# A change to a kernel

A Trainium2 kernel in Tile. Each change is traced through the code before it is run; then its result is given, and at the end why.

## The inputs

From the reference program:

~~~python
D_MODEL = 1024
BATCH = 1
SEQ = 2048
DEPTH = 1
MEM_LEN = 256
RMS_EPS = 1e-6
RW_HEADS = 8
RW_HEAD_DIM = 64
RW_WIDTH = RW_HEADS * RW_HEAD_DIM
DECAY_LORA = 64
AAA_LORA = 64
LNX_EPS = 64e-5
L2_EPS = 1e-12
SW_HEADS = 8
SW_KV_HEADS = 2
SW_GROUP = SW_HEADS // SW_KV_HEADS
SW_HEAD_DIM = 64
SW_WIDTH = SW_HEADS * SW_HEAD_DIM
SW_KV_WIDTH = SW_KV_HEADS * SW_HEAD_DIM
WINDOW = 128
BLOCK = 128
ROPE_THETA = 10000.0
NEG_INF = -1e30
X_HEADS = 4
X_HEAD_DIM = 128
X_WIDTH = X_HEADS * X_HEAD_DIM
N_BRANCHES = 3
IN_SPLITS = (RW_WIDTH, RW_WIDTH, RW_WIDTH, DECAY_LORA, AAA_LORA, RW_WIDTH,
             SW_WIDTH, SW_KV_WIDTH, SW_KV_WIDTH, SW_WIDTH,
             X_WIDTH, X_WIDTH,
             N_BRANCHES * D_MODEL)
IN_WIDTH = sum(IN_SPLITS)
kernel_name = 'hybrid_rwkv7_swa_sink_memxattn_gated'
~~~

The reference program's inputs, by name, type and shape:

~~~text
x: float32 [1, 2048, 1024]
mem: float32 [1, 256, 1024]
positions: int32 [1, 2048]
norm_g: float32 [1, 1024]
mem_norm_g: float32 [1, 1024]
w_in: float32 [1, 1024, 7552]
mu_rkv: float32 [1, 3, 512]
mu_wa: float32 [1, 2, 64]
w0: float32 [1, 512]
w2: float32 [1, 64, 512]
a0: float32 [1, 512]
a2: float32 [1, 64, 512]
k_k: float32 [1, 512]
k_a: float32 [1, 512]
r_k: float32 [1, 8, 64]
lnx_g: float32 [1, 512]
lnx_b: float32 [1, 512]
q_norm_g: float32 [1, 64]
k_norm_g: float32 [1, 64]
sinks: float32 [1, 8]
xq_norm_g: float32 [1, 128]
xk_norm_g: float32 [1, 128]
w_mem_kv: float32 [1, 1024, 1024]
w_proj_a: float32 [1, 512, 1024]
w_proj_b: float32 [1, 512, 1024]
w_proj_c: float32 [1, 512, 1024]
w_out: float32 [1, 1024, 1024]
~~~

## The kernel

This version passes the check below. Parts that the changes do not touch are left out, as marked.

~~~python
import math
from contextlib import ExitStack
import numpy as np
import concourse.bass as bass
import concourse.tile as tile
from concourse import mybir
F32 = mybir.dt.float32
F32R = mybir.dt.float32r
BF16 = mybir.dt.bfloat16
I32 = mybir.dt.int32
AF = mybir.ActivationFunctionType
ALU = mybir.AluOpType
AX = mybir.AxisListType
PSUM = bass.MemoryType.PSUM
T, D, M = 2048, 1024, 256
# ... lines 16 to 21 stand in the diff
DEC = 0.5 * math.exp(-0.5)
B_R, B_K, B_V, B_WA, B_ZA, B_Q, B_SK, B_SV, B_ZB, B_XQ, B_ZC, B_G = 0, 4, 8, 12, 13, 17, 21, 22, 23, 27, 31, 35
PV = {}
_n = 0
for _name, _w in (("norm_g", 8), ("mem_norm_g", 8), ("mu_r", 4), ("mu_k", 4), ("mu_v", 4), ("mu_wa", 1),
                  ("w0", 4), ("a0", 4), ("k_k", 4), ("k_a", 4), ("r_k", 4), ("lnx_g", 4), ("lnx_b", 4),
                  ("q_g", 1), ("k_g", 1), ("xq_g", 1), ("xk_g", 1)):
    PV[_name] = (_n, _w)
    _n += _w
NPV = _n
LAT = {"PE": 200, "DVE": 45, "ACT": 35, "POOL": 80, "SP": 30}
NAMES = {mybir.EngineType.PE: "PE", mybir.EngineType.DVE: "DVE", mybir.EngineType.Activation: "ACT",
         mybir.EngineType.Pool: "POOL", mybir.EngineType.SP: "SP"}
class Step:
    def __init__(self, ins, masks):
        self.ins, self.eng = ins, NAMES[ins.engine]
# ... lines 38 to 44 stand in the diff
        return isinstance(self.ins, mybir.InstDMA)
    @staticmethod
    def region(ap, masks):
        t, dims = ap.tensor, tuple(tuple(d) for d in ap.ap)
        if not hasattr(t, "source_name"):
            return None
        if t._space != bass.MemoryType.SB:
            return t.name, 1, 1, dims, t._space == PSUM, ap.dtype
        row = math.prod(list(t.shape)[1:])
        key = dims, ap.offset, row
        if key not in masks:
            p, f = divmod(ap.offset, row)
            m = 1 << f
            for st, n in reversed(dims[1:]):
                if st:
                    m = sum(m << st * i for i in range(n)) if st * n < 4096 else -1
            masks[key] = sum(1 << q for q in range(p // 32, (p + dims[0][1] - 1) // 32 + 1)), m
        return (t.name, *masks[key], dims, False, ap.dtype)
    def n(self, r):
        return math.prod(d[1] for d in r[3][1:])
    def cost_PE(self):
        out, mov, w = self.writes[0], *self.reads[:2]
        n = self.n(out)
# ... lines 68 to 89 stand in the diff
        two = len(self.reads) > 1
        self.dur = (1300 if n > 256 else 900 if n > 64 else 450 + 150 * n) if two else 180 + 0.8 * n
        self.busy = self.dur + 80
    def cost_SP(self):
        self.dur, self.busy = 2200, 420
def steps(instructions, manual, ahead=1000):
    out, masks, seen, byname, opener = [], {}, {}, {}, {}
    for ins in instructions:
        if isinstance(ins, mybir.BassTilePoolBoundary):
            continue
        s = Step(ins, masks)
        for rs, w in ((s.reads, False), (s.writes, True)):
            for name, parts, words, _, psum, _ in rs:
                s.before |= {q for q, w2, p2, m2 in seen.get(name, ()) if (w or w2 or psum) and q is not s and p2 & parts and m2 & words}
        for name, parts, words, *_ in s.reads:
            seen.setdefault(name, []).append((s, False, parts, words))
        for name, parts, words, *_ in s.writes:
            old = seen.setdefault(name, [])
            old[:] = [x for x in old if x[0] is s or x[2] & ~parts or x[3] & ~words] + [(s, True, parts, words)]
        s.before |= {byname[x] for x in manual.get(ins.name, ())}
        s.before |= {opener.setdefault(r[0], s) for r in s.writes + s.reads} - {s}
        for b in s.before:
            b.after.append(s)
        byname[ins.name] = s
        s.rank = len(out)
        if any(r[0].startswith("whl") and (s.bytes or r[5] == F32R) for r in s.writes):
            s.rank = max(s.rank - ahead, min(s.rank, 15))
        if s.eng != "PE" and any(r[4] for r in s.reads):
            s.rank -= 600
        if s.eng == "DVE" and s.writes and s.writes[0][0].startswith(("ibc", "Yi")):
            s.rank += 500
        out.append(s)
    return out
class Tag:
    def __init__(self, bufs):
        self.free, self.queue = [None] * bufs, []
def lay_out(tc, todo):
    metas = {tag: meta.bufs for p in tc.info.pools if p.space != bass.MemoryType.DRAM for tag, meta in p.tag_meta.items()}
    source = {t.name: t.source_name for t in tc.info.tiles}
# ... lines 129 to 134 stand in the diff
            if source[r[0]] in tags and r[0] not in opened:
                opened.add(r[0])
                s.opens.append(r[0])
                tags[source[r[0]]].queue.append(r[0])
    left = {name: len(u) for name, u in users.items()}
    heads = {tag: 0 for tag in tags}
    clock = {e: 0.0 for e in NAMES.values()}
    ready, parked = {e: {} for e in clock}, set()
    orders = {e: [] for e in clock}
    missing = {s: len(s.before) for s in todo}
    def seen_by(s, b):
        if b.eng == s.eng:
# ... lines 147 to 153 stand in the diff
                return None
# ... lines 155 to 160 stand in the diff
        if at is None:
            parked.add(s)
            ready[s.eng].pop(s, None)
        else:
            parked.discard(s)
            ready[s.eng][s] = max([at] + [seen_by(s, b) for b in s.before])
    last = {name: {} for name in users}
    for s in todo:
        if not missing[s]:
            offer(s)
    tile, fp32, wires = (128, 128), False, 0
    for _ in todo:
        best = None
        for e, rs in ready.items():
            if rs:
                at = max(clock[e], min(rs.values()))
                if best is None or at < best[0]:
                    best = at, e
        at, e = best
# ... lines 180 to 186 stand in the diff
            if s.dense and fp32:
                clock[e] += 95
            elif s.tile != tile and s.tile[1] < 128:
                clock[e] += 49
            tile, fp32 = s.tile, not s.dense
        else:
            clock[e] = at + s.busy
        s.end = at + s.dur
        if s.bytes:
            wires = s.end = max(wires, s.end) + s.bytes / 330
        del ready[e][s]
        orders[e].append(s)
        again = set()
        for name in s.opens:
# ... lines 201 to 203 left out
            again.add(tag)
        for name in {r[0] for r in s.reads + s.writes}:
            if e not in last[name] or last[name][e].end < s.end:
                last[name][e] = s
            left[name] -= 1
            if not left[name] and source[name] in tags:
                tags[source[name]].free.append(name)
                again.add(source[name])
        for a in s.after:
            missing[a] -= 1
            if not missing[a]:
                offer(a)
        if again:
# ... lines 217 to 224 stand in the diff
            tc.add_manual_dep(b.ins, a.ins.name, how, reason="order")
def build(tc, A, nsb=4):
    nc = tc.nc
    es = ExitStack()
    V, S, G, PE = nc.vector, nc.scalar, nc.gpsimd, nc.tensor
    def pool(name, bufs, **kw):
# ... lines 231 to 237 stand in the diff
    gp_ = pool("gp", NG)
    bp = pool("bp", 1)
    cp = pool("cp", 1)
    xp = pool("xp", 1)
    def g2(dt=F32, shape=(128, TB)):
        return gp_.tile(list(shape), dt, name="g2")
    ps = pool("ps", 1, space=PSUM)
    def mm_ps():
        return ps.tile([128, 512], F32, name="mm", bufs=2)
    def rw_ps():
        return ps.tile([128, 512], F32, name="rw", bufs=2)
    def s_ps():
        return ps.tile([128, 512], F32, name="as_", bufs=2)
    def o_ps():
        return ps.tile([128, 512], F32, name="oo", bufs=1)
    manual = {}
    def behind(later, earlier, done=False):
        manual.setdefault(later.ins.name, []).append(earlier.ins.name)
        tc.add_manual_dep(later.ins, earlier.ins.name, mybir.DependencyInfo(
            mybir.DependencyClass.Sync if done else mybir.DependencyClass.NoSync, mybir.DependencyReason.DATA), reason="order")
    def const(name, shape, src=None):
        t = (bp if name == "ident" else fp if name == "eye32" else cp).tile(shape, F32, name="c_" + name)
        nc.sync.dma_start(t, A[name] if src is None else src)
# ... lines 261 to 266 left out
    ident = const("ident", [128, 128])
# ... lines 268 to 274 left out
                xt = g2() if h else rp.tile([128, TB], F32, name="rt", bufs=NRT)
# ... lines 276 to 278 left out
    bones = const("bones", [128, 2])
# ... lines 280 to 283 left out
    def pcol(name, i=0):
        o, w = PV[name]
        return pv[:, o + i:o + i + 1]
# ... lines 287 to 295 left out
    def dcol(name, i=0):
        return dv[:, DV[name][0] + i:DV[name][0] + i + 1]
# ... lines 298 to 309 left out
    def rpow(out, in_, add, scale=1.0):
# ... lines 311 to 316 left out
    dp = pool("dp", 1, space=bass.MemoryType.DRAM)
    kept = {}
    def wblock(src, key=None):
        w = wp.tile([128, 2, 512], F32R, name="whl")
        if key in kept:
            nc.sync.dma_start(w.bitcast(F32), kept[key])
            return w[:, 0], w[:, 1]
        raw = wp.tile([128, 512], F32, name="whl")
        nc.sync.dma_start(raw, src)
        S.activation(w[:, 0], raw, AF.Copy)
        V.tensor_tensor(w[:, 1], raw, w[:, 0].bitcast(F32), op=ALU.subtract)
        if key is not None and nsb > 1:
            kept[key] = dp.tile([128, 2, 512], F32, name=f"k{len(kept)}")
            nc.sync.dma_start(kept[key], w.bitcast(F32))
        return w[:, 0], w[:, 1]
    def wtiles(src, k, key=None):
        for b in range(2):
            hi, lo = (t.rearrange("p (k c) -> p k c", k=k // 2) for t in wblock(src[:, b * 512:(b + 1) * 512], key and key + (b,)))
# ... lines 335 to 342 left out
    def norm_T(src_rows, ntile, g, hi, lo, ahead=None):
# ... lines 344 to 352 left out
        for h in range(0, ntile, 2):
            xs = ahead[h // 2] if ahead else load(h)
            for i, xt in zip((h, h + 1), xs):
                for u in range(2):
                    sq = rp.tile([128, 512], BF16, name="ibc", bufs=2)
                    if ahead and u:
                        V.tensor_tensor_reduce(sq, xt[u], xt[u], 1.0, 0.0, ALU.mult, ALU.add, ss[:, i, u:u + 1])
                    else:
                        S.activation(sq, xt[u], AF.Square, accum_out=ss[:, i, u:u + 1])
            V.tensor_tensor(rs[:, h:h + 2], ss[:, h:h + 2, 0], ss[:, h:h + 2, 1], op=ALU.add)
            rpow(rs[:, h:h + 2], rs[:, h:h + 2], EPS, 1.0 / D)
            for i, xt in zip((h, h + 1), xs):
                for u in range(2):
                    V.tensor_scalar(xt[u], xt[u], rs[:, i:i + 1], None, op0=ALU.mult)
            for k in range(0, 8, 2):
                pt = (s_ps if ahead and k % 4 else rw_ps)().rearrange("p (k t) -> p k t", k=2)
                for kk in range(2):
                    for i, xt in enumerate(xs):
                        PE.transpose(pt[:, kk, i * 128:(i + 1) * 128], xt[k // 4][:, (k + kk) % 4 * 128:(k + kk) % 4 * 128 + 128], ident)
                for kk in range(2):
                    o = slice(h * 128, (h + 2) * 128)
                    a, b = (t[(k + kk) // 2][:, (k + kk) % 2, o] if isinstance(t, list) else t[:, k + kk, o] for t in (hi, lo))
                    S.activation(a, pt[:, kk, :256], AF.Copy, scale=g[:, k + kk:k + kk + 1])
                    V.scalar_tensor_tensor(b, pt[:, kk, :256], g[:, k + kk:k + kk + 1], a.bitcast(F32), op0=ALU.mult, op1=ALU.subtract)
    def proj(blk, hT, n=TB):
        o = mm_ps()
        gemm3(o[:, :n], [(w, (hT[0][:, k, :n], hT[1][:, k, :n])) for k, w in enumerate(wtiles(A["w_in"][blk], 8, ("in", blk)))])
        return o
    def tok_stat(sq, nh, ntile, out):
# ... lines 382 to 387 stand in the diff
        w = 128 // nh
        rep = tmp()[:, :ntile * 128]
        V.tensor_copy(rep.rearrange("p (a b) -> p a b", b=w), st[:, :ntile * nh].unsqueeze(2).to_broadcast([128, ntile * nh, w]))
        for i in range(ntile):
            PE.transpose(out[:, i * 128:(i + 1) * 128], rep[:, i * 128:(i + 1) * 128], ident)
    cosT = bp.tile([128, TB], F32, name="cosT")
    sinT = bp.tile([128, TB], F32, name="sinT")
    def rope_tables(b):
        TWO_PI = 2 * math.pi
        parts, rest = [], TWO_PI
        for _ in range(3):
            m, e = math.frexp(rest)
            q = math.ldexp(math.floor(m * 512), e - 9)
            parts.append(q)
            rest -= q
        parts.append(float(np.float32(rest)))
        if True:
            o = slice(b * TB, (b + 1) * TB)
            pi = g2(I32)
            nc.sync.dma_start(pi, A["positions"][:, o].to_broadcast([128, TB]))
            an = g2()
            V.tensor_copy(an, pi)
            V.tensor_scalar(an, an, ropec[:, 0:1], None, op0=ALU.mult)
            ni = g2(I32)
# ... lines 412 to 414 left out
            for c in parts:
                V.scalar_tensor_tensor(an, nf, -c, an, op0=ALU.mult, op1=ALU.add)
            nj = g2(I32)
            V.tensor_scalar(nj, an, 1.0 / TWO_PI, None, op0=ALU.mult)
            V.tensor_copy(nf, nj)
            for c in parts:
                V.scalar_tensor_tensor(an, nf, -c, an, op0=ALU.mult, op1=ALU.add)
            V.tensor_scalar(an, an, math.pi, -math.pi, op0=ALU.min, op1=ALU.max)
            S.activation(nf, an, AF.Sin)
            V.tensor_scalar(sinT, nf, ropec[:, 1:2], None, op0=ALU.mult)
            S.activation(nf, an, AF.Sin, scale=0.5)
            V.tensor_tensor(nf, nf, nf, op=ALU.mult)
            V.tensor_scalar(cosT, nf, -2.0, 1.0, op0=ALU.mult, op1=ALU.add)
    HALVES = [(i + 16) % 32 for i in range(32)]
    def rope(out, u):
        sh = g2()
        V.stream_shuffle(sh, u, HALVES)
        V.tensor_tensor(u, u, cosT, op=ALU.mult)
        V.tensor_tensor(sh, sh, sinT, op=ALU.mult)
        V.tensor_tensor(out, u, sh, op=ALU.add)
    Kd = [dp.tile([128, 2, M], F32, name=f"mk{h}") for h in range(4)]
    Vd = dp.tile([128, 2, 512], F32, name="mv")
    def hT_tiles():
        return (hp.tile([128, 8, TB], F32R, name="hH"), hp.tile([128, 8, TB], F32R, name="hL"))
    def mem_norm():
# ... lines 440 to 445 stand in the diff
            o = mm_ps()[:, :M]
            gemm3(o, [(w, (mT[0][k], mT[1][k])) for k, w in enumerate(wtiles(A["w_mk"][h], 8))])
            sq = g2()[:, :M]
            S.activation(sq, o, AF.Square)
            kg = g2()[:, :M]
            S.activation(kg, o, AF.Copy, scale=dcol("xg"))
            kgs[h] = sq, kg
        def stats(h):
            st = s_ps()
            tok_stat(kgs[h][0], 1, 2, st)
            rs = xp.tile([128, 8], F32, name="st8", bufs=2)
# ... lines 457 to 459 left out
        def scaled(h):
# ... lines 461 to 464 left out
            km = rp.tile([128, 2, M], F32R, name="km", bufs=2)
            S.activation(km[:, 0], kg, AF.Copy)
            V.tensor_tensor(km[:, 1], kg, km[:, 0].bitcast(F32), op=ALU.subtract)
            nc.sync.dma_start(Kd[h], km.bitcast(F32))
        o = [o_ps(), s_ps()]
        for h in range(6):
# ... lines 471 to 480 left out
            for k in range(4 * h - 16, 4 * h - 12):
                wh, wl = wblock(A["w_mv"][k])
# ... lines 483 to 493 left out
    G.memset(carry[0], 0.0)
    Sst = bp.tile([128, 4, 64], F32, name="Sst")
    G.memset(Sst, 0.0)
    Pt = cp.tile([128, NC_, 65], F32, name="Pt")
    G.memset(Pt, 1.0)
    def chunks(t):
        return t.rearrange("p (c t) -> p c t", t=C)
    def shift(o, blk, mu, omu, sb, tag, bufs=1):
        t = rp.tile([128, TB], F32, name=tag, bufs=bufs)
        S.activation(t, o, AF.Copy, scale=omu)
        V.scalar_tensor_tensor(t[:, 1:], o[:, :TB - 1], mu, t[:, 1:], op0=ALU.mult, op1=ALU.add)
        V.scalar_tensor_tensor(t[:, 0:1], carry[sb % 2][:, blk:blk + 1], mu, t[:, 0:1], op0=ALU.mult, op1=ALU.add)
        V.tensor_copy(carry[1 - sb % 2][:, blk:blk + 1], o[:, TB - 1:TB])
        return t
    def tmp(tag="rt", bufs=NRT):
        return rp.tile([128, TB], F32, name=tag, bufs=bufs)
    EV, OD = slice(0, 64), slice(64, 128)
    pend = []
    def rwkv_prep(p, i, Z, sb, hT, lwla, group):
        def big(name):
            if not i:
                return rp.tile([128, NC_, 128], F32, name=name)
            t = wp.tile([128, NC_, 128], F32, name="whl")
            G.memset(t[:, 0, 0:1], 0.0)
# ... lines 518 to 532 stand in the diff
        S.activation(ta, pa, AF.Tanh, scale=0.5, bias=dcol("ha0", p))
        V.tensor_scalar(th, th, 1.0, None, op0=ALU.add)
        cum = tmp()
        V.tensor_tensor_scan(cum, smask, th, 0.0, ALU.mult, ALU.add)
        S.activation(Pt[:, :, 1:], chunks(cum), AF.Exp, scale=-DEC)
        Pl = xp.tile([128, NC_], F32, name="Pl", bufs=4)
        S.activation(Pl, Pt[:, :, C], AF.Copy)
        iP = tmp()
        S.activation(iP, cum, AF.Exp, scale=DEC)
        while pend:
# ... lines 543 to 545 left out
        S.activation(sq, k, AF.Square, scale=pcol("k_k", p))
        st = rw_ps()
        tok_stat(sq, 2, 4, st)
        rs = xp.tile([128, 8], F32, name="st8", bufs=2)
        V.tensor_scalar(rs, st[:, :8], 1e-24, None, op0=ALU.max)
        V.reciprocal(rs, rs)
        rs2 = rw_ps()
        bcast_T(rs2, rs, 2, 4)
        kkh = tmp()
        V.tensor_scalar(kkh, k, dcol("hk_k", p), None, op0=ALU.mult)
        t1 = tmp()
        V.tensor_tensor(chunks(t1), chunks(kkh), Pt[:, :, :C], op=ALU.mult)
        for Q, h in ((QE, EV), (QO, OD)):
            V.scalar_tensor_tensor(Q[h, :, :C], chunks(t1)[h], -2.0, chunks(rs2)[h], op0=ALU.mult, op1=ALU.mult)
        t2 = tmp()
        V.scalar_tensor_tensor(t2, ta, 1.0, kkh, op0=ALU.add, op1=ALU.mult)
        for s, h in ((0, EV), (1, OD)):
            V.tensor_tensor(bk[h, :, s], chunks(t2)[h], chunks(iP)[h], op=ALU.mult)
        f = tmp()
        S.activation(f, ta, AF.Identity, scale=dcol("hk_a", p), bias=dcol("ohk_a", p))
        V.tensor_tensor(k, k, f, op=ALU.mult)
        for s, h in ((1, EV), (0, OD)):
            V.tensor_tensor(bk[h, :, s], chunks(k)[h], chunks(iP)[h], op=ALU.mult)
        rpj = proj(B_R + p, hT)
# ... lines 570 to 577 stand in the diff
            for c in range(4):
                for (Q, h, oh), g in zip(two, gs):
                    PE.matmul(g[:, c], BK[h, c0 + c], Q[h, c0 + c], start=True, stop=True)
            for (Q, h, oh), g in zip(two, gs):
                V.tensor_tensor(AB[h, c0:c0 + 4], g[h], gmask[h].unsqueeze(1).to_broadcast([64, 4, 128]), op=ALU.mult)
                V.tensor_tensor(Q[oh, c0:c0 + 4], g[oh], gmask[oh].unsqueeze(1).to_broadcast([64, 4, 128]), op=ALU.mult)
        Nc = rp.tile([128, NC_, 32], F32, name="Nc")
        for q in range(4):
            qs = slice(32 * q, 32 * q + 32)
            S.activation(Nc[qs], AB[qs, :, 32 * (q % 2):32 * (q % 2) + 32], AF.Copy)
        yield 6.862
        Y = rp.tile([128, NC_, 32], F32, name="Yi")
        V.tensor_copy(Y, eye32.unsqueeze(1).to_broadcast([128, NC_, 32]))
        for s in range(31):
            n = 31 - s
            bc = rp.tile([128, NC_, 32], F32, name="ibc", bufs=2)
            V.stream_shuffle(bc[:, :, :n], Nc[:, :, s + 1:], [s] * 32)
            V.tensor_tensor(bc[:, :, :n], bc[:, :, :n], Y[:, :, s:s + 1].to_broadcast([128, NC_, n]), op=ALU.mult)
            V.tensor_tensor(Y[:, :, s + 1:], Y[:, :, s + 1:], bc[:, :, :n], op=ALU.add)
        yield 18.909
        X = rp.tile([128, NC_, 32], F32, name="ibc", bufs=2)
        V.transpose(X.rearrange("p a b -> p (a b)"), Y.rearrange("p a b -> p (a b)"))
        for q in range(4):
            qs = slice(32 * q, 32 * q + 32)
# ... lines 602 to 613 stand in the diff
        halves = [(slice(b, b + 32), slice(b + 32, b + 64)) for b in (0, 64)]
        for c in range(NC_):
            for u, l in halves:
# ... lines 617 to 628 stand in the diff
        Zc = Z[:, i].rearrange("p e (c o) v -> p e c o v", o=2)
        for o, h in enumerate((EV, OD)):
            S.activation(Zc[OD, 0, :, o], pv_[h, :, 0], AF.Copy)
            S.activation(Zc[EV, 1, :, o], pv_[h, :, 1], AF.Copy)
        for c in range(NC_):
            for u, l in halves:
                PE.matmul(po[u, c], R[l, c], Y[l, c], start=True, stop=True)
        for u, l in halves:
            S.activation(AB[u, :, 32:64], po[u, :NC_], AF.Copy)
# ... lines 638 to 644 stand in the diff
        HH = [(i, e, h, g) for i, g in enumerate(group) for e, h in ((0, EV), (1, OD))]
        ycs = []
        def burst(ms, prev=None, after=()):
            for m in ms:
                for u in after:
                    behind(m, u, True)
                if prev:
                    behind(m, prev)
                after, prev = (), m
            return prev
        def yslot(i, c, e):
            return yps[OD if (c + e) % 2 else EV, i, c % per // 2, e]
        def from_u(c):
            return [PE.matmul(yslot(i, c, e), g[2][h, c, C:], Z[h, i, e, c], start=False, stop=i == n - 1 and c % per == per - 1) for i, e, h, g in HH]
        upds = []
        for c in range(NC_):
            if c % per == 0:
                yps = ps.tile([128, n, per // 2, 2, C], F32, name="yps", bufs=1)
            pw = rw_ps()[:, :n * C].rearrange("p (i t) -> p i t", i=n)
            prev = burst([PE.matmul(pw[h, i], g[1][e][:, c, :C], Z[:, i, e, c], start=True, stop=True) for i, e, h, g in HH], None, upds)
            burst([PE.matmul(yslot(i, c, e), g[1][e][:, c, C:], Z[:, i, e, c], start=i == 0 and c % per == 0, stop=False) for i, e, h, g in HH], prev)
            W = rp.tile([128, n, C], F32, name="W", bufs=1)
            V.tensor_copy(W, pw)
            SP = rp.tile([128, n, C], F32, name="SP", bufs=1)
            for i, e, h, g in HH:
                S.activation(SP[h, i], Z[h, i, e, c], AF.Copy, scale=g[4][h, c:c + 1])
            pu = rw_ps()[:, :n * C].rearrange("p (i t) -> p i t", i=n)
            prev = burst([PE.matmul(pu[h, i], g[2][h, c, :C], W[h, i], start=True, stop=True) for i, e, h, g in HH])
            if c % per:
# ... lines 674 to 682 stand in the diff
                burst(from_u(c), prev, upds[:1])
                mean = xp.tile([128, 8], F32, name="st8", bufs=2)
                V.tensor_reduce(mean, yps.rearrange("p i t e v -> p (i t e) v"), axis=AX.X, op=ALU.add)
                V.tensor_scalar(mean, mean, 1.0 / C, None, op0=ALU.mult)
                for i in range(n):
                    if c < per:
                        ycs.append(tmp())
                    V.tensor_tensor(chunks(ycs[i])[:, c // per * per:(c // per + 1) * per], yps[:, i].rearrange("p t e v -> p (t e) v"),
                                    mean[:, i * per:(i + 1) * per].unsqueeze(2).to_broadcast([128, per, C]), op=ALU.subtract)
        for (p, _, _, _, _, yt), yc in zip(group, ycs):
            ysq = tmp()
            S.activation(ysq, yc, AF.Square)
            var = xp.tile([128, 8], F32, name="var", bufs=2)
            V.tensor_reduce(var, chunks(ysq), axis=AX.X, op=ALU.add)
            rpow(var, var, 64e-5, 1.0 / C)
            z = silu2(B_ZA + p, hT)
            def rest(p=p, yt=yt, yc=yc, var=var, z=z):
                V.tensor_tensor(chunks(yc), chunks(yc), var.unsqueeze(2).to_broadcast([128, NC_, C]), op=ALU.mult)
                pt = rw_ps()
                for i in range(4):
                    PE.transpose(pt[:, i * 128:(i + 1) * 128], yc[:, i * 128:(i + 1) * 128], ident)
                yn = tmp()
                S.activation(yn[EV], pt[EV], AF.Identity, scale=dcol("hlnx_g", p)[EV], bias=dcol("hlnx_b", p)[EV])
                yo, po_ = (t.rearrange("p (i a t) -> p i a t", a=2, t=C) for t in (yn[OD], pt[OD]))
# ... lines 707 to 716 left out
        S.activation(t, o, AF.Tanh, scale=0.5)
        V.scalar_tensor_tensor(t, t, 1.0, o, op0=ALU.add, op1=ALU.mult)
# ... lines 719 to 723 left out
        V.tensor_tensor(b, y, a.bitcast(F32), op=ALU.subtract)
        yh.append(a)
        yl.append(b)
    def cross_head(h, sb, hT, yh, yl):
# ... lines 728 to 734 left out
        V.tensor_tensor(ql, o, qh.bitcast(F32), op=ALU.subtract)
# ... lines 736 to 745 left out
        for t2 in range(2):
            sp = s_ps().rearrange("p (a m) -> p a m", a=2)
            for i in range(2):
                tk = slice((2 * t2 + i) * 128, (2 * t2 + i + 1) * 128)
# ... lines 750 to 779 left out
        V.tensor_tensor(z, oo, z, op=ALU.mult)
# ... lines 781 to 795 left out
        S.activation(kg, kp, AF.Copy, scale=pcol("k_g"))
# ... lines 797 to 804 left out
        V.tensor_tensor(kg, kg, bc, op=ALU.mult)
# ... lines 806 to 824 left out
        S.activation(qg, qp, AF.Copy, scale=pcol("q_g"))
# ... lines 826 to 866 left out
        V.tensor_scalar(dn, dn, 2.0, None, op0=ALU.mult)
# ... lines 868 to 886 left out
        V.tensor_tensor(z, ops_, z, op=ALU.mult)
# ... lines 888 to 892 left out
        S.activation(t, gp, AF.Tanh, scale=0.5)
        return t
    def merge(i, yh, yl, accs, hT, first=False, orange=range(8), gates=None):
        for o in orange:
            yield 3.718
            w = [t.rearrange("p (k c) -> p k c", k=4) for t in wblock(A["w_proj"][i, o], ("proj", i, o))]
# ... lines 899 to 901 left out
            if first:
                acc = mp.tile([128, TB], F32, name="mB")
                V.scalar_tensor_tensor(acc, g, 1.0, pp, op0=ALU.add, op1=ALU.mult)
                accs.append(acc)
            else:
                V.scalar_tensor_tensor(g, g, 1.0, pp, op0=ALU.add, op1=ALU.mult)
                V.tensor_tensor(accs[o], accs[o], g, op=ALU.add)
    def output(sb, accs):
        mh, ml = [], []
        for o in range(8):
            a = g2(F32R)
            S.activation(a, accs[o], AF.Copy)
            b = mp.tile([128, TB], F32R, name="mB")
            V.tensor_tensor(b, accs[o], a.bitcast(F32), op=ALU.subtract)
            mh.append(a)
# ... lines 917 to 930 stand in the diff
                V.scalar_tensor_tensor(xr, op[tt], 0.5, xr, op0=ALU.mult, op1=ALU.add)
                nc.scalar.dma_start(A["out"][rows, n * 512:(n + 1) * 512], xr)
    def masks():
        for t, n in ((gmask, "gmask"), (amask, "amask")):
            full = g2()[:, :t.shape[1]]
            nc.sync.dma_start(full, A[n])
            G.tensor_copy(t, full)
    def x_norm(sb):
        t = hT_tiles()
        norm_T(lambda i: A["x"][sb * TB + i * 128:sb * TB + (i + 1) * 128, :], 4, pcols("norm_g"), *t, ahead=None if sb else x0)
# ... lines 941 to 953 stand in the diff
        def stream_r():
            n = 2 if sb else 1
            for p0 in range(0, 4, n):
                group, Z = [], rp.tile([128, 2, 2, NC_, C], F32, name="Z")
                for p in range(p0, p0 + n):
                    yield from rwkv_prep(p, p - p0, Z, sb, hT, lwla, group)
                yield from rwkv_chain(group, Z, hT, yas)
            while pend:
                pend.pop(0)()
            yield 0.412
        def stream_f():
            for h in range(4):
                yield from cross_head(h, sb, hT, *yc_)
            rope_tables(sb)
            yield from swa_kv(sb, hT)
            yield 6.938
            for j in range(4):
                yield from weave(swa_pair(j, sb, hT, *yb), merge(2, *yc_, accs, hT, first=True, orange=(2 * j, 2 * j + 1)))
            yield from merge(1, *yb, accs, hT)
            for o in range(8):
                gates.append(gate(0, o, hT))
# ... lines 975 to 979 left out
        for _ in weave(stream_r(), slower(stream_f(), 1.531)):
# ... lines 981 to 983 left out
        for _ in merge(0, *ya, accs, hT, gates=gates):
# ... lines 985 to 994 left out
        live.sort(key=lambda x: x[:2])
# ... lines 996 to 1006 left out
def perm64():
    return np.concatenate([np.r_[0:16], np.r_[32:48], np.r_[16:32], np.r_[48:64]])
def host(inputs):
    f = np.float32
    g = {k: np.asarray(v)[0] if k not in ("x", "mem", "positions") else np.asarray(v) for k, v in inputs.items()}
    pm = perm64()
    w = g["w_in"]
    cols = np.arange(w.shape[1])
    for base, n in ((2176, 8), (2688, 2)):
        cols[base:base + 64 * n] = (base + 64 * np.arange(n)[:, None] + pm[None, :]).ravel()
    w = w[:, cols]
    A = {}
    A["w_in"] = w.reshape(8, 128, 59, 128).transpose(2, 1, 0, 3).reshape(59, 128, 1024)
    A["w_proj"] = np.stack([g["w_proj_" + b].reshape(4, 128, 8, 128).transpose(2, 1, 0, 3).reshape(8, 128, 512) for b in "abc"])
    A["w_out"] = g["w_out"].reshape(8, 128, 2, 512).transpose(2, 0, 1, 3)
    A["w_mk"] = g["w_mem_kv"][:, :512].reshape(8, 128, 4, 128).transpose(2, 1, 0, 3).reshape(4, 128, 1024)
    A["w_mv"] = g["w_mem_kv"][:, 512:].reshape(8, 128, 512)
    A["x"] = g["x"][0]
    A["mem"] = g["mem"][0]
    A["positions"] = g["positions"]
    pvs = {"norm_g": g["norm_g"], "mem_norm_g": g["mem_norm_g"], "mu_r": g["mu_rkv"][0], "mu_k": g["mu_rkv"][1],
           "mu_v": g["mu_rkv"][2], "mu_wa": g["mu_wa"].reshape(-1), "w0": g["w0"], "a0": g["a0"], "k_k": g["k_k"],
           "k_a": g["k_a"], "r_k": g["r_k"].reshape(-1), "lnx_g": g["lnx_g"], "lnx_b": g["lnx_b"],
           "q_g": np.tile(g["q_norm_g"][pm], 2), "k_g": np.tile(g["k_norm_g"][pm], 2),
# ... lines 1031 to 1037 stand in the diff
    kj = np.arange(256)[None, :]
    A["amask"] = np.where((kj > pI) & (kj <= pI + 128), 0.0, -1e30).astype(f)
    A["bones"] = (pI // 64 == np.arange(2)[None, :]).astype(f)
    A["eye32"] = (pI % 32 == np.arange(32)[None, :]).astype(f)
    ch = pm[np.arange(128) % 64]
    inv = INV[ch % 32]
    A["ropec"] = np.stack([inv, np.where(ch < 32, -1.0, 1.0).astype(f)], axis=1)
    return {k: np.ascontiguousarray(v) for k, v in A.items()}
INV = (10000.0 ** (-np.arange(32) / 32)).astype(np.float32)
# ... lines 1047 to 1053 stand in the diff
        A[n] = nc.dram_tensor("in_" + n, a.shape, mybir.dt.from_np(a.dtype), kind="ExternalInput").ap()
    A["out"] = nc.dram_tensor("out_0", (T, D), F32, kind="ExternalOutput").ap()
    with tile.TileContext(nc) as tc:
        build(tc, A)
    r = run_bass_kernel_spmd(nc, [arrays], core_ids=[0])
    return r.results[0]["out_0"].reshape(1, T, D)
~~~

## The check

Each version is built for the chip and then run in the instruction-level simulator with its race detector on. The run must end, and the outputs must be finite and agree with the reference within bounds. A version can fail by a data race, a semaphore race, a deadlock, NaN or inf, wrong values, a read of memory that it has not written, or a refusal by the build. The simulator fills memory that was never written with NaN and refuses most reads of bytes that still belong to an earlier tile. Tile gives a tile its slot at its first write; tiles of one tag take their slots in the order in which the code first writes them, while other ready work may be reordered; a deadlock over slots is found when the kernel is built. The race detector takes semaphore waits and drains, with what follows from them, as order. Queue order serves between TensorE's matmuls and transposes, except in the row-tile case below; on another engine it does not order a compute instruction's write after an earlier compute instruction's read, whatever the distance. It also counts as data races, when nothing orders them, two engines on one PSUM bank and 32-partition quadrant, reads included; two matmuls from different row tiles of one tiling mode into one bank and quadrant; and two Pool instructions in which different Q7 cores both read or both write the same 16 partitions, the cores being counted from each operand's start partition. A wait on an engine's compute instruction covers its earlier compute instructions. Most reads of SBUF or PSUM bytes last written under another tensor's name are refused, padding included.

## Change 1, to the kernel above

~~~diff
--- before.py
+++ after.py
@@ -16,6 +16,8 @@
 TB = 512
 NG = 12
 NRT = 6
+PASSES = 4
+RING = 10
 C = 64
 NC_ = TB // C
 EPS = 1e-6
@@ -38,7 +40,7 @@
         self.reads, self.writes = ([self.region(a.bass_ap, masks) for a in aps if getattr(a, "bass_ap", None) is not None]
                                    for aps in (ins.ins, ins.outs))
         self.reads, self.writes = ([r for r in l if r] for l in (self.reads, self.writes))
-        self.before, self.after, self.opens, self.end = set(), [], [], None
+        self.before, self.after, self.opens, self.end, self.held = set(), [], [], None, set()
         self.bytes = 512 * self.n((self.writes + self.reads)[0]) if self.is_dma() else 0
         getattr(self, "cost_" + ("SP" if self.bytes else self.eng))()
     def is_dma(self):
@@ -68,22 +70,26 @@
         self.tile = tuple(128 if r[3][0][1] > 64 else 64 if r[3][0][1] > 32 else 32 for r in (mov, out))
         self.dense = mov[5] == F32R
         if self.dense:
-            self.busy = 14 + 0.424 * n
+            self.busy = max(110, 13.5 + 0.417 * n)
         elif self.ins.is_transpose:
-            self.busy = 108 if self.tile[0] == 128 else 55
+            self.busy = 109 if self.tile[0] == 128 else 63
         elif self.tile[1] == 128:
-            self.busy = 223 + max(0, n - 128) * 1.7 if self.tile[0] == 128 else 175 + max(0, n - 128) * 0.9
+            self.busy = 223 + max(0, n - 128) * 1.7
         else:
-            self.busy = max(58, 0.86 * n)
+            self.busy = max(58, 0.86 * n) if self.tile[1] > 32 else 34
         self.dur = max(270, self.busy + 160)
     def cost_ACT(self):
         r = self.reads[0]
-        self.dur = (170 if r[4] else 206) + 0.83 * self.n(r) + 90 * (len(self.reads) - 1 + len(self.writes) - 1)
+        self.dur = (170 if r[4] else 206) + 0.83 * self.n(r) + 90 * max(0, len(self.reads) - 1)
+        if self.ins.func == AF.Sin:
+            self.dur += 1300
         self.busy = self.dur - 85
     def cost_DVE(self):
         r, two = self.reads[0] if self.reads else self.writes[0], sum(self.n(x) > 1 for x in self.reads) > 1
         slow = two or r[4] or type(self.ins).__name__ not in ("InstTensorScalarPtr", "InstTensorCopy", "InstMemset")
         self.dur = 155 + (1.05 if slow else 0.53) * self.n(r) + 30 * (len(self.reads) - 1)
+        if getattr(self.ins, "is_tensor_tensor_scan", False):
+            self.dur = 150 + 2.1 * self.n(r)
         self.busy = max(60, self.dur - 85)
     def cost_POOL(self):
         n = self.n(self.writes[0])
@@ -129,6 +135,7 @@
     tags = {tag: Tag(b) for tag, b in metas.items()}
     users, opened = {}, set()
     for s in todo:
+        s.opens, s.held = [], set()
         for name in {r[0] for r in s.reads + s.writes}:
             users.setdefault(name, []).append(s)
         for r in s.writes:
@@ -147,7 +154,7 @@
             return 0 if s.eng == "PE" else b.end + 30
         return b.end + LAT[s.eng]
     def room(s):
-        at = 0.0
+        at, s.held = 0.0, set()
         for name in s.opens:
             t = tags[source[name]]
             if t.queue[heads[source[name]]] != name or not t.free:
@@ -155,6 +162,7 @@
             old = t.free[0]
             if old:
                 at = max([at] + [seen_by(s, b) for b in last[old].values()])
+                s.held = s.held | set(last[old].values())
         return at
     def offer(s):
         at = room(s)
@@ -180,7 +188,7 @@
         can = [s for s, t in ready[e].items() if t <= at]
         s = min(can, key=lambda s: s.rank)
         if e == "PE":
-            s = min(can, key=lambda s: (s.dense, fp32 and s.tile != tile, s.rank))
+            s = min(can, key=lambda s: (fp32 and s.tile != tile, s.rank))
             if s.tile != tile:
                 at += 95
             clock[e] = at + s.busy
@@ -217,8 +225,38 @@
             for a in [a for rs in (parked, *ready.values()) for a in rs if any(source[n] in again for n in a.opens)]:
                 offer(a)
     return orders
+def latest(orders):
+    due = {}
+    for l in orders.values():
+        for s in l:
+            due[s] = float("inf")
+    final = max(s.end for s in due)
+    following = {}
+    for l in orders.values():
+        for a, b in zip(l, l[1:]):
+            following[a] = b
+    back = {}
+    for s in due:
+        for b in s.before | s.held:
+            back.setdefault(b, []).append(s)
+    for s in sorted(due, key=lambda s: -(s.end - s.dur)):
+        t = final - s.dur
+        if s in following and s.eng == "PE":
+            t = min(t, due[following[s]] - max(s.busy, following[s].end - following[s].dur - (s.end - s.dur) if s.eng == "PE" and False else s.busy))
+        for a in back.get(s, ()):
+            t = min(t, due[a] - s.dur - (0 if a.eng == s.eng == "PE" else 30 if a.eng == s.eng else LAT[a.eng]))
+        due[s] = t
+    return due
 def order(tc, manual):
-    orders = lay_out(tc, steps(list(tc.nc.cur_bb.bb.instructions), manual))
+    todo = steps(list(tc.nc.cur_bb.bb.instructions), manual)
+    tries = []
+    for _ in range(PASSES):
+        orders = lay_out(tc, todo)
+        tries.append((max(s.end for l in orders.values() for s in l), len(tries), orders))
+        due = latest(orders)
+        for s in todo:
+            s.rank = due[s]
+    orders = min(tries, key=lambda t: t[:2])[2]
     how = mybir.DependencyInfo(mybir.DependencyClass.NoSync, mybir.DependencyReason.DATA)
     for l in orders.values():
         for a, b in zip(l, l[1:]):
@@ -231,7 +269,7 @@
         return es.enter_context(tc.tile_pool(name=name, bufs=bufs, **kw))
     fp = pool("fp", 1)
     hp = pool("hp", 1)
-    wp = pool("wp", 8)
+    wp = pool("wp", RING)
     rp = pool("rp", 1)
     yp = pool("yp", 4)
     mp = pool("mp", 9)
@@ -382,6 +420,8 @@
         rhs = bones if nh == 2 else ones1
         for i in range(ntile):
             PE.matmul(out[:, i * nh:(i + 1) * nh], sq[:, i * 128:(i + 1) * 128], rhs, start=True, stop=True)
+    bones2 = cp.tile([128, 128], F32R, name="bones2")
+    V.tensor_copy(bones2.rearrange("p (a b) -> p a b", b=64), bones.unsqueeze(2).to_broadcast([128, 2, 64]))
     ones1 = cp.tile([128, 1], F32, name="ones1")
     V.memset(ones1, 1.0)
     def bcast_T(out, st, nh, ntile):
@@ -440,6 +480,24 @@
         m4 = [[mp.tile([128, 2, M], F32R, name="mB") for _ in range(4)] for _ in range(2)]
         norm_T(None, 2, pcols("mem_norm_g"), *m4, ahead=[mem0])
         return [[t[k // 2][:, k % 2] for k in range(8)] for t in m4]
+    LRd = dp.tile([128, 4, 512], F32, name="lr")
+    def low_rank():
+        for i, h, l in ((0, EV, OD), (1, OD, EV)):
+            raw, hi, lo = g2(), g2(F32R), g2(F32R)
+            nc.sync.dma_start(raw, A["w2a2"][i])
+            S.activation(hi, raw, AF.Copy)
+            G.memset(lo[l].bitcast(F32), 0.0)
+            V.tensor_tensor(lo[h], raw[h], hi[h].bitcast(F32), op=ALU.subtract)
+            for u, t in ((0, hi), (1, lo)):
+                nc.sync.dma_start(LRd[:, 2 * i + u], t.bitcast(F32))
+    def low_split(t):
+        out = []
+        for h, l in ((EV, OD), (OD, EV)):
+            x = rp.tile([128, TB], F32R, name="lr%d" % len(out))
+            S.activation(x[h], t[h], AF.Copy)
+            V.tensor_tensor(x[l], t[h], x[h].bitcast(F32), op=ALU.subtract)
+            out.append(x)
+        return out
     def mem_kv(mT):
         kgs, sts = {}, {}
         def keys(h):
@@ -518,15 +576,14 @@
             return t
         QE, QO, AB, BK = (big(n) for n in ("QE", "QO", "AB", "BK"))
         bk = BK.rearrange("p c (s t) -> p c s t", t=C)
-        bkT = BK.rearrange("p c f -> p (c f)").rearrange("p (e c t) -> p e c t", e=2, t=C)
         kp = proj(B_K + p, hT)
         k = shift(kp, B_K + p, pcol("mu_k", p), dcol("omu_k", p), sb, "rk_")
-        w2a2 = xp.tile([128, 128], F32, name="rep", bufs=2)
-        nc.sync.dma_start(w2a2, A["w2a2"][:, p * 128:(p + 1) * 128])
-        pw = rw_ps()
-        PE.matmul(pw, w2a2[EV], lwla[EV], start=True, stop=True)
-        pa = rw_ps()
-        PE.matmul(pa, w2a2[OD], lwla[OD], start=True, stop=True)
+        w4 = xp.tile([128, 4, 128], F32R, name="w4", bufs=2)
+        nc.sync.dma_start(w4.bitcast(F32), LRd[:, :, p * 128:(p + 1) * 128])
+        pw, pa = rw_ps(), rw_ps()
+        for d, o in enumerate((pw, pa)):
+            for u in range(2):
+                PE.matmul(o, w4[:, 2 * d + u], lwla[d], start=u == 0, stop=u == 1)
         th = tmp()
         S.activation(th, pw, AF.Tanh, scale=0.5, bias=dcol("hw0", p))
         ta = tmp()
@@ -570,8 +627,16 @@
         r = shift(rpj, B_R + p, pcol("mu_r", p), dcol("omu_r", p), sb, "rr_")
         for Q, h in ((QE, EV), (QO, OD)):
             V.tensor_tensor(Q[h, :, C:], chunks(r)[h], Pt[h, :, 1:], op=ALU.mult)
-        V.tensor_tensor(r, r, k, op=ALU.mult)
+        V.scalar_tensor_tensor(r, r, dcol("hr_k", p), k, op0=ALU.mult, op1=ALU.mult)
+        rkh, rkl = (rp.tile([128, TB], F32R, name="rt", bufs=NRT) for _ in range(2))
+        S.activation(rkh, r, AF.Copy)
+        V.tensor_tensor(rkl, r, rkh.bitcast(F32), op=ALU.subtract)
         yield 12
+        pb = rw_ps()
+        PE.matmul(pb, bones2, rkh, start=True, stop=False)
+        PE.matmul(pb, bones2, rkl, start=False, stop=True)
+        yt = yp.tile([128, TB], F32, name="ya")
+        S.activation(yt, pb, AF.Copy)
         for c0 in range(0, NC_, 4):
             two = ((QE, EV, OD), (QO, OD, EV))
             gs = [rw_ps().rearrange("p (c t) -> p c t", c=4) for _ in two]
@@ -602,12 +667,11 @@
             S.activation(AB[qs, :, 32 * (q % 2):32 * (q % 2) + 32], Y[qs], AF.Copy)
         vp = proj(B_V + p, hT)
         v = shift(vp, B_V + p, pcol("mu_v", p), dcol("omu_v", p), sb, "rk_")
-        pks = [chunks(rw_ps()) for _ in range(2)]
+        pks = [rw_ps().rearrange("p (c t) -> p c t", c=4) for _ in range(2)]
         for c in range(NC_):
-            for pk, h in zip(pks, (EV, OD)):
-                PE.transpose(pk[:, c], BK[h, c], ident[h, h])
-        for e in range(2):
-            S.activation(bkT[:, e], pks[e], AF.Copy)
+            PE.transpose(pks[c // 4][:, c % 4], BK[:, c], ident)
+        for k in range(2):
+            S.activation(BK[:, 4 * k:4 * k + 4], pks[k], AF.Copy)
         R = rp.tile([128, NC_, 32], F32, name="ibc", bufs=2)
         pr = rw_ps().rearrange("p (c t) -> p c t", t=32)
         po = pr[:, NC_:]
@@ -617,12 +681,7 @@
                 PE.matmul(pr[l, c], AB[u, c, 32:64], X[u, c], start=True, stop=True)
         for u, l in halves:
             V.tensor_copy(R[l], pr[l, :NC_])
-        pb = rw_ps()
-        rkb = xp.tile([128, 2, 64], F32, name="rep", bufs=2)
-        V.tensor_scalar(rkb, bones.unsqueeze(2).to_broadcast([128, 2, 64]), dcol("hr_k", p), None, op0=ALU.mult)
-        PE.matmul(pb, rkb.rearrange("p a b -> p (a b)"), r, start=True, stop=True)
-        yt = yp.tile([128, TB], F32, name="ya")
-        V.tensor_tensor(yt, pb, v, op=ALU.mult)
+        V.tensor_tensor(yt, yt, v, op=ALU.mult)
         pv_ = rw_ps().rearrange("p (c e v) -> p c e v", c=NC_ // 2, e=2)
         for c in range(NC_ // 2):
             PE.transpose(pv_[:, c].rearrange("p e v -> p (e v)"), v[:, 2 * c * C:2 * (c + 1) * C], ident)
@@ -638,7 +697,7 @@
         yield 2.967
         for e, h in ((0, EV), (1, OD)):
             S.activation(Z[h, i, e, 0], Sst[h, p], AF.Copy)
-        group.append((p, (QE, QO), AB, bkT, Pl, yt))
+        group.append((p, (QE, QO), AB, BK, Pl, yt))
     def rwkv_chain(group, Z, hT, yas):
         n = len(group)
         per = NC_ // n
@@ -674,9 +733,9 @@
                 prev = burst(from_u(c - 1), prev)
             V.tensor_copy(Z[EV, :n, 0, c], pu[EV])
             upd = V.tensor_copy(Z[OD, :n, 1, c], pu[OD])
-            pS = rw_ps()[:, :n * C].rearrange("p (i t) -> p i t", i=n)
-            prev = burst([PE.matmul(pS[h, i], g[3][:, e, c], Z[:, i, e, c], start=True, stop=True) for i, e, h, g in HH], prev, [upd])
-            upds = [V.scalar_tensor_tensor(Sst[h, g[0]] if c == NC_ - 1 else Z[h, i, e, c + 1], pS[h, i], g[4][h, c:c + 1], SP[h, i], op0=ALU.mult, op1=ALU.add)
+            pS = rw_ps()[:, :n * 2 * C].rearrange("p (i e t) -> p i e t", i=n, e=2)
+            prev = burst([PE.matmul(pS[:, i], g[3][:, c], Z[:, i, :, c], start=True, stop=True) for i, g in enumerate(group)], prev, [upd])
+            upds = [V.scalar_tensor_tensor(Sst[h, g[0]] if c == NC_ - 1 else Z[h, i, e, c + 1], pS[h, i, e], g[4][h, c:c + 1], SP[h, i], op0=ALU.mult, op1=ALU.add)
                     for i, e, h, g in HH]
             yield 4.247
             if c % per == per - 1:
@@ -917,14 +976,20 @@
             ml.append(b)
         for n in range(2):
             op = [mm_ps(), s_ps(), mm_ps(), s_ps()]
-            for k in range(8):
-                wh, wl = wblock(A["w_out"][n, k], ("out", n, k))
+            last = n == 1 and sb == nsb - 1
+            ws = [wblock(A["w_out"][n, k], ("out", n, k)) for k in range(8)] if last else None
+            def add(k, tt, wh, wl):
+                tk = slice(tt * 128, (tt + 1) * 128)
+                PE.matmul(op[tt], mh[k][:, tk], wh, start=k == 0, stop=False)
+                PE.matmul(op[tt], mh[k][:, tk], wl, start=False, stop=False)
+                PE.matmul(op[tt], ml[k][:, tk], wh, start=False, stop=k == 7)
+            for k in range(0 if last else 8):
+                w = wblock(A["w_out"][n, k], ("out", n, k))
                 for tt in range(4):
-                    tk = slice(tt * 128, (tt + 1) * 128)
-                    PE.matmul(op[tt], mh[k][:, tk], wh, start=k == 0, stop=False)
-                    PE.matmul(op[tt], mh[k][:, tk], wl, start=False, stop=False)
-                    PE.matmul(op[tt], ml[k][:, tk], wh, start=False, stop=k == 7)
+                    add(k, tt, *w)
             for tt in range(4):
+                for k in range(8 if last else 0):
+                    add(k, tt, *ws[k])
                 rows = slice(sb * TB + tt * 128, sb * TB + (tt + 1) * 128)
                 xr = g2()
                 nc.scalar.dma_start(xr, A["x"][rows, n * 512:(n + 1) * 512])
@@ -941,13 +1006,15 @@
         return t
     mT = mem_norm()
     hT = x_norm(0)
+    low_rank()
     masks()
     for _ in mem_kv(mT):
         pass
     for sb in range(nsb):
         wa = proj(B_WA, hT)
-        lwla = shift(wa, B_WA, pcol("mu_wa"), dcol("omu_wa"), sb, "lwla")
+        lwla = shift(wa, B_WA, pcol("mu_wa"), dcol("omu_wa"), sb, "rt", NRT)
         S.activation(lwla[EV], lwla[EV], AF.Tanh)
+        lwla = low_split(lwla)
         yas = []
         ya, yb, yc_ = ([], []), ([], []), ([], [])
         accs = []
@@ -1031,7 +1098,7 @@
            "xq_g": g["xq_norm_g"], "xk_g": g["xk_norm_g"]}
     A["pv"] = np.concatenate([pvs[n].reshape(PV[n][1], 128).T for n in PV], axis=1)
     A["sinks"] = np.broadcast_to(g["sinks"][None, :], (128, 8))
-    A["w2a2"] = np.concatenate([g["w2"], g["a2"]], axis=0)
+    A["w2a2"] = np.stack([np.concatenate([g[n], g[n]], axis=0) for n in ("w2", "a2")])
     A["ident"] = np.eye(128, dtype=f)
     pI, cI = np.arange(128)[:, None], np.arange(128)[None, :]
     A["gmask"] = np.where(cI < 64, pI % 64 < cI, pI % 64 <= cI - 64).astype(f)
@@ -1047,7 +1114,7 @@
 def kernel(**inputs):
     import concourse.bacc as bacc
     from concourse.bass_utils import run_bass_kernel_spmd
-    nc = bacc.Bacc("TRN2", target_bir_lowering=False, num_devices=1)
+    nc = bacc.Bacc("TRN2", target_bir_lowering=False, num_devices=1, dynamic_dma_scratch_size=1024)
     arrays, A = {}, {}
     for n, a in host(inputs).items():
         arrays["in_" + n] = a
~~~

### Trace

1. Hunks in order.
- `PASSES = 4`, `RING = 10`: ordering passes, slots of tag "whl".
- `Step.held`, cost formulas, `room`, PE pick, `latest`, `order`: NoSync order edges only.
- `wp = pool("wp", RING)`: 8 to 10 slots.
- `bones2`: new F32R [128,128] in `cp`, written by VectorE.
- `LRd` (DRAM), `low_rank` (six "g2" tiles), `low_split` (tags lr0, lr1).
- `bkT` removed; `w4` F32R, bufs 2, replaces `w2a2`; `pw`, `pa` take two matmuls each.
- `r` scaled by `hr_k`, split into `rkh`, `rkl` (tag "rt"); `pb` ("rw") and `yt` ("ya") move earlier.
- `pks`: full 128x128 transposes written back into `BK`.
- Old `pb`/`rkb` block removed; `yt *= v`.
- `group` carries `BK`; `pS` becomes [128,n,2,64].
- `output`: last half loads 8 "whl" blocks first.
- `low_rank()` call; `lwla` moves to "rt", then splits.
- Host `w2a2` becomes [2,128,512]; `dynamic_dma_scratch_size=1024`.

2. SBUF space, per partition. A "whl" slot is [2,512] x 4 B = 4096 B.
- Added: two slots 8192, `bones2` 512, lr0 and lr1 4096, `w4` 4x128x4x2 = 4096. Sum 16896 B.
- Freed: tag "lwla" 2048 B. Tag "rep" (2 x 512 = 1024 B) loses both printed users; other users would stand in omitted lines.
- The Trainium skill, "SBUF — State Buffer", puts the descriptor scratch at 16 KiB. A size of 1024 returns 15360 B.
- Net: 16896 − 2048 − 15360 = −512 B, or −1536 B without "rep". The build needs no more than before.
- Every printed DMA is issued from `nc.sync` or `nc.scalar`, so none needs the software rings.

3. `low_rank`: is every byte of `lo` written before the DMA reads it? For i=0, `G.memset(lo[l]...)` covers OD and the subtract covers EV. For i=1 the halves swap. `hi` is written whole. `LRd` slots 0 and 1 come from i=0, slots 2 and 3 from i=1, so all four are filled. The memset has one operand, so its Q7 cores are counted from one start partition; the two memsets of `lo`, on OD and on EV, share no 16 partitions with each other. `raw[h]`, `hi[h]`, `lo[h]` start on the same partition. Both DMA sides are F32 through `bitcast`, so no cast falls on the sync queue.

4. A memset into an F32R tile through an F32 view then goes to DRAM, not to a matmul. `w4.bitcast(F32)` filled by DMA and fed to a matmul has the form of `wblock`'s kept path: already rounded bits are copied unchanged. `lo` and `hi` are rounded by their F32R writes, and zero is exact.

5. Values of the low-rank product. For d=0, `out[0]` has EV = hi(t[EV]) and OD = lo(t[EV]). u=0 weights are [w2hi; w2hi], giving w2hi·xhi + w2hi·xlo. u=1 weights are [w2lo; 0], giving w2lo·xhi. For d=1, `out[1]` has OD = hi(t[OD]) and EV = lo. The weights [a2hi; a2hi] and [0; a2lo] pair a2lo with the OD hi half, as needed. The Tanh on `lwla[EV]` precedes the split. `start=u == 0` clears each own bank once.

6. `V.tensor_tensor(x[l], t[h], x[h]...)`: can the output start on another partition? Both inputs start at `h`. The Trainium skill, "VectorE: DVE Perf Modes", has the back end compare the start partitions of the SBUF inputs, and the hang needs inputs in different quadrants. Neither condition holds. The output is 64 partitions at 64 or 0, a quadrant-aligned start. Whether the builder allows that 64-partition shift on VectorE, the Trainium skill does not say; this stays an open risk.

7. Tag "rt", 6 slots: does `rkh`/`rkl` exhaust it? Order of allocation in prep: th, ta, cum, iP, pend's `yn`, sq, rep, kkh, t1, t2, f, rkh, rkl. `yc` tiles from the previous chain are released once `pend` drains, before sq. By `rkh`, ta is last read by `f`, iP by the `bk` writes, f by `k *= f`. All these readers precede `rkh` and need no later "rt" tile. The two new tiles free after the `pb` matmuls, which need only an "rw" slot, released by earlier readers. `lwla` in "rt" is dead after `low_split`. stream_f's use of the tag is partly omitted.

8. Tag "ya", 4 slots: `yt` is now opened earlier in the same prep. One per p, four per superblock if `silu`-side lines add none; those lines (707 to 723) are left out. For sb=1, p=0, `yt` waits on sb=0's readers, all traced before the loop turns. The count per superblock is unchanged, and only its start moved. Values: bones2ᵀ·(r·hr_k·k) sums within each 64-channel head, equal to the old `rkb`ᵀ·(r·k). `bones` is loaded at line 279, before `bones2`. `r` is read for `Q` before the in-place scale.

9. `pks`. `pks[0]` holds c=0..3 and `pks[1]` c=4..7, 4x128 = 512 columns each, one bank each. All are full-array transposes, so no row tiles share a bank. After the copy, `BK[:, c]` has partition (s,t) and column = channel. Column block EV is old `bkT[:,0,c]`, block OD is `bkT[:,1,c]`. The ScalarE overwrite of `BK` follows the gram matmuls and transposes by Tile's cross-engine write-after-read waits. For i=1 the tile is a "whl" slot of 8x128x4 = 4096 B, fully written by the four `bk` writes.

10. `pS`. With n=2: 2x2x64 = 256 columns; n=1: 128. lhsT `BK[:, c]` is [128,128] and rhs `Z[:, i, :, c]` is [128,2,64], so the output is [128,2,64]. The update reads `pS[EV,i,0]` and `pS[OD,i,1]`, the old products. Is all of `Z[:, i, e, c]` written? The old matmul read the same full-partition slices for both e. At c=0 the Sst copy and then `pu` fill `Z[h,..]`, and the V half comes from `Zc`. At c=7 the update of c=6 stands in place of the Sst copy. The second `start=True` clears bits only, and nothing accumulates. `after=[upd]` covers the earlier `Z[EV]` copy on the same engine.

11. `output`, last half (n=1, sb=3). The blocks are in `kept` since sb=0, so each takes one slot: 8 ≤ 10, with no raw tiles. The QE/QO/AB/BK "whl" tiles are dead by then. Each `op[tt]` runs k=0 with start through k=7 with stop in its own bank. The "mm" and "as_" tags have 2 slots each, and earlier holders are released by n=0's readers.

12. Ordering code. Nested `self.ins.func` in `cost_ACT`: DMAs on the scalar queue have `bytes` and go to `cost_SP`. Printed ScalarE instructions are all `S.activation`; `rpow` and other omitted lines cannot be checked. In `cost_ACT`, `max(0, ...)` guards nothing, since `self.reads[0]` is taken before it. In `latest`, `due` is preset to inf for every step, so lookups never fail. `tries` is compared on `t[:2]`. `opens` is reset per pass. `lay_out` honours `before` and tag queues, so each order is executable. The edges are NoSync additions; Tile's data waits remain. Reordering on PE could interleave groups, but the `yps` order is pinned by `burst`, and `steps` keeps the traced order of matmuls that write one PSUM tile.

13. Weighing. No printed line gives a certain fault. Possible ones, by which is met first: a Python or builder refusal (`func`, the shifted VectorE output, space), then a slot deadlock under the new order. The riskiest new access is the cross-partition write `x[l]` in `low_split`. The forecast is a pass.

Verdict before the run: it passes the check (chance of passing: 66 in 100).

### Result

The version passed the check. It also gave the right result on a Trainium2 chip.

## Why change 1 passed

A near version read memory that it had not written, or went out of bounds:

~~~text
RuntimeError: Attempt to read data for sbuf tensor Z_732 (id: 135) accessed memory that's uninitialized
~~~

From that version to this one:

~~~diff
--- before.py
+++ after.py
@@ -17,5 +17,5 @@
 NG = 12
 NRT = 6
-PASSES = 3
+PASSES = 4
 RING = 10
 C = 64
@@ -582,7 +582,7 @@
         nc.sync.dma_start(w4.bitcast(F32), LRd[:, :, p * 128:(p + 1) * 128])
         pw, pa = rw_ps(), rw_ps()
-        for i, o in enumerate((pw, pa)):
+        for d, o in enumerate((pw, pa)):
             for u in range(2):
-                PE.matmul(o, w4[:, 2 * i + u], lwla[i], start=u == 0, stop=u == 1)
+                PE.matmul(o, w4[:, 2 * d + u], lwla[d], start=u == 0, stop=u == 1)
         th = tmp()
         S.activation(th, pw, AF.Tanh, scale=0.5, bias=dcol("hw0", p))
@@ -734,7 +734,7 @@
             V.tensor_copy(Z[EV, :n, 0, c], pu[EV])
             upd = V.tensor_copy(Z[OD, :n, 1, c], pu[OD])
-            pS = rw_ps()[:, :n * C].rearrange("p (i t) -> p i t", i=n)
-            prev = burst([PE.matmul(pS[h, i], g[3][:, c, h], Z[:, i, e, c], start=True, stop=True) for i, e, h, g in HH], prev, [upd])
-            upds = [V.scalar_tensor_tensor(Sst[h, g[0]] if c == NC_ - 1 else Z[h, i, e, c + 1], pS[h, i], g[4][h, c:c + 1], SP[h, i], op0=ALU.mult, op1=ALU.add)
+            pS = rw_ps()[:, :n * 2 * C].rearrange("p (i e t) -> p i e t", i=n, e=2)
+            prev = burst([PE.matmul(pS[:, i], g[3][:, c], Z[:, i, :, c], start=True, stop=True) for i, g in enumerate(group)], prev, [upd])
+            upds = [V.scalar_tensor_tensor(Sst[h, g[0]] if c == NC_ - 1 else Z[h, i, e, c + 1], pS[h, i, e], g[4][h, c:c + 1], SP[h, i], op0=ALU.mult, op1=ALU.add)
                     for i, e, h, g in HH]
             yield 4.247
~~~

The most fragile place is the index `i` of `rwkv_prep(p, i, Z, ...)`, which selects the pair's half of `Z`. The line that keeps it right is `for d, o in enumerate((pw, pa))`.

The near version wrote `for i, o in enumerate((pw, pa))`. A Python loop target rebinds the function's parameter, so `i` is 1 after the loop. The rule comes from the code, not from a skill page.

The later writers `Zc = Z[:, i]` and `S.activation(Z[h, i, e, 0], Sst[h, p], AF.Copy)` then fill index 1. For sb=0, `n` is 1 and the caller passes `p - p0` = 0. `rwkv_chain` numbers its group afresh with `enumerate(group)`, so it reads index 0, which nothing wrote.

The message names `Z_732` as uninitialized but gives no instruction. The reader is likely the first chain matmul, `PE.matmul(pw[h, i], g[1][e][:, c, :C], Z[:, i, e, c], ...)` at c=0.

These writers and this reader also stand in the passing kernel. There `d` leaves `i` at 0 or 1 as passed, so the writers and the chain use the same index. The `big` tiles were unaffected in both versions, since they are made before the loop. The near version on a chip: not run.

The trace in hindsight. Step 10 decided it, by asking whether all of `Z[:, i, e, c]` is written. It named the right writers but took `i` as given, and leaned partly on "The old matmul read the same full-partition slices". Step 5 ran the `d` loop for values only and never tested its name against the parameter `i`. Step 13 ranked `x[l]` in `low_split` as riskiest instead.

Step 2 guessed that 1024 counts bytes per partition. Steps 7, 8 and 12 rested on left-out lines. The result settles the space, the shifted VectorE output, the `func` lookup and the slot deadlock; the chip run gave the right values.

To carry over. When a change adds a Python loop inside a builder function, check its loop variables against the function's parameters and follow any rebound name to later tile indices. A writer and a reader that get their index from different scopes must be shown to agree on the first trip.
